# A change to a kernel

A Trainium2 kernel in raw Bass. Each change is traced through the code before it is run; then its result is given, and at the end why.

## The inputs

From the reference program:

~~~python
D_MODEL = 1024
BATCH = 1
SEQ = 256
DEPTH = 1
RET_WIDTH = D_MODEL
RET_HEADS = 8
RET_HEAD_DIM = RET_WIDTH // RET_HEADS
RET_CHUNK = 128
ROPE_BASE = 10000.0
LRU_WIDTH = D_MODEL
LRU_BLOCKS = 8
LRU_BLOCK_DIM = LRU_WIDTH // LRU_BLOCKS
LRU_C = 8.0
CONV_WIDTH = 4
MIX_WIDTH = RET_WIDTH + LRU_WIDTH
IN_SPLITS = (RET_WIDTH, 2 * RET_WIDTH, 3 * RET_WIDTH, 4 * RET_WIDTH, 4 * RET_WIDTH + LRU_WIDTH)
IN_WIDTH = 4 * RET_WIDTH + 2 * LRU_WIDTH
NORM_EPS = 1e-6
DEPTH_2 = 2
CTX_LEN = 256
GRID_W = 64
N_BRANCH = 3
BRANCH_W = D_MODEL // 2
HEAD_DIM = 64
ML_HEADS = 4
ML_HEAD_DIM = BRANCH_W // ML_HEADS
ML_CHUNK = 64
GQA_HEADS = BRANCH_W // HEAD_DIM
GQA_KV_HEADS = 2
GQA_GROUP = GQA_HEADS // GQA_KV_HEADS
NA_HEADS = BRANCH_W // HEAD_DIM
NA_WIN_R = 8
NA_WIN_C = 16
Q_BLOCK = 128
ROPE_THETA = 10000.0
FFN_DIM = ((8 * D_MODEL // 3 + 127) // 128) * 128
CONV_K = 3
EPS = 1e-6
IN_SPLITS_2 = tuple(sum(IN_SIZES[:i + 1]) for i in range(len(IN_SIZES) - 1))
def setup_inputs(seed=0):
    out = dict(first_inputs(seed))
    for name, value in second_inputs(seed + 1).items():
        if name != "x":
            out[name + "_2"] = value
    return out
def setup_inputs(seed=0):
    import zlib
    import numpy as np
    out = dict(_drawn_inputs(seed))
    spreads = {}
    factors = {'conv_b': 2.829,
     'gate_a_b': 34.225,
     'gate_x_b': 23.445,
     'g_post_ffn_2': 2.762,
     'g_ml_out_2': 3.097,
     'g_q_2': 8.0,
     'g_k_2': 8.0,
     'na_rpb_2': 25.557,
     'conv_b_2': 5.458}
    for name, (base, spread) in spreads.items():
        noise = np.random.default_rng([zlib.crc32(name.encode()), seed]).standard_normal(out[name].shape)
        drawn = base * np.exp(spread * noise) if base else spread * noise
        out[name] = jnp.asarray(drawn.astype(out[name].dtype))
    for name, factor in factors.items():
        out[name] = (out[name] * factor).astype(out[name].dtype)
    return out
~~~

## The kernel

This version passes the check below. Parts that the changes do not touch are left out, as marked.

~~~python
from contextlib import ExitStack
import numpy as np
import concourse.bass as bass
from concourse import mybir
F32 = mybir.dt.float32
F32R = mybir.dt.float32r
ACT = mybir.ActivationFunctionType
ALU = mybir.AluOpType
AX = mybir.AxisListType
P = 128
D = 1024
KD = D // P
# ... lines 13 to 15 left out
COLS = 512
# ... lines 17 to 20 left out
MOD_CHUNKS = 6 * D // COLS
# ... lines 22 to 98 left out
def build(nc, wst, x_in, ctx_in, vec_in, tab_in, rot_in, decay_in, gatew_in, rowg_in, gout_in, bias_in, out, plan,
# ... lines 100 to 105 left out
    resid = [sb("resid_c", [P, NT, D], 0), sb("resid_x", [P, NT, D], 8 * KB)]
    hT_hi = sb("hT_hi", [P, KD, TT], 16 * KB, F32R)
    hT_lo = sb("hT_lo", [P, KD, TT], 32 * KB, F32R)
    w_raw = sb("w_raw", [P, RING, KP * COLS], 48 * KB)
    w_hi = sb("w_hi", [P, RING, KP, COLS], 64 * KB, F32R)
    w_lo = sb("w_lo", [P, RING, KP, COLS], 80 * KB, F32R)
# ... lines 112 to 124 left out
    v1 = sb("v1", [P, NT, D], R + 48 * KB)
    sg = sb("sg", [P, NT, D], R + 56 * KB)
# ... lines 127 to 131 left out
    xn1 = sb("xn1", [P, NT, D], R + 32 * KB)
    xt_tmp = sb("xt_tmp", [P, KD, T], R + 48 * KB)
    onrm = sb("onrm", [P, 2, T], 40 * KB)
    gout_row = sb("gout_row", [P, D], R + 64 * KB)
    S = R
    xn = sb("xn", [P, 2 * NT, D], S)
    o_mix = sb("o_mix", [P, 2 * NT, D], S)
# ... lines 139 to 161 left out
    o_ffn = sb("o_ffn", [P, 2 * NT, D], 16 * KB)
# ... lines 163 to 173 left out
    mrow = small("mrow", [P, 2, COLS])
# ... lines 175 to 189 left out
    gain_mix = sb("gain_mix", [P, 2, D], R + 56.0625 * KB)
    gain_ffn = sb("gain_ffn", [P, 2, D], rows_at)
    junk_mix = sb("junk_mix", [P, 4, COLS], R + 48.0625 * KB)
    junk_ffn = sb("junk_ffn", [P, 4, COLS], 32 * KB)
# ... lines 194 to 199 left out
    bank = [es.enter_context(nc.psum_tensor(f"bank{b}", [P, 512], F32)) for b in range(8)]
# ... lines 201 to 215 left out
        def next(self, key):
            self.n += 1
            plan[(self.name, key)] = (self.name, self.n)
            return self.sem, 1
# ... lines 220 to 267 left out
    post_ms = Counter("post_ms")
# ... lines 269 to 288 left out
    stat_ready = Counter("stat_ready")
# ... lines 290 to 298 left out
    def take(pe, key, pool="rot"):
# ... lines 300 to 311 left out
    def psum(key):
        return bank[plan.get(("bank", key), (0, 1))[0]]
    def filled_at(key):
        kind, b, n, _ = plan.get(("filled", key), ("bank", 0, 1, 0))
        return bank_filled[b] if kind == "bank" else piece_used, n
# ... lines 317 to 320 left out
        last = l == LAYERS - 1
# ... lines 322 to 332 left out
    class Steps:
# ... lines 334 to 336 left out
        def next(self):
            return self.tell(self.chain, self.chain.n)
        def tell(self, counter, key):
            inc = counter.next(key)
            self.at = counter.name, counter.n
            return inc
        def drain(self, key):
            b, n = plan.get(("bank", key), (0, 1))
            self.at = f"bank_drained{b}", n
            return bank_drained[b], 1
        def last(self):
            return by_name[self.at[0]], self.at[1]
        def mark(self, counter, key):
            plan[(counter.name, key)] = self.at
    A, W = Steps("act_chain"), Steps("dve_chain")
    with nc.Block() as block:
# ... lines 353 to 382 left out
        def _(pe):
# ... lines 384 to 433 left out
            def gemm_tok(key, tts, x_hi, x_lo, tiles=KD, cols=COLS, at=0, **more):
# ... lines 435 to 778 left out
        def _(act):
# ... lines 780 to 791 left out
            def mod_rows(l, c):
                ahead(("mod", l, c))
                act.wait_ge(*filled_at(("mod", l, c)))
                if c >= 2:
                    act.wait_ge(*filled_at(("modT", l, c - 2)))
                a.activation(mrow[0:4, c % 2, :], psum(("mod", l, c))[0:4, :], ACT.Copy).then_inc(*A.drain(("mod", l, c)))
# ... lines 798 to 804 left out
            a.activation(rs[:, 0:2], ss[:, 0:2], ACT.Sqrt, scale=1.0 / D, bias=eps[:]).then_inc(*A.tell(root_ready, "b1"))
# ... lines 806 to 815 left out
            for g in range(KD // 2):
                ahead(("xT", g))
                act.wait_ge(*filled_at(("xT", g)))
                ps = psum(("xT", g))
                for j in range(2):
                    k = 2 * g + j
                    a.activation(xt_tmp[:, k, :], ps[:, j * T:(j + 1) * T], ACT.Copy, scale=V("norm_in_g", k))\
                        .then_inc(*(A.drain(("xT", g)) if j else A.next()))
# ... lines 824 to 826 left out
            for c in range(12):
                for g in range(2):
                    key = (("in", c), g)
                    if c < 2:
                        ahead(key)
                        act.wait_ge(*filled_at(key))
                        b = 4 * c + 2 * g
                        a.activation(xlT[:, b:b + 2, 3:T + 3], psum(key)[:].rearrange("p (b t) -> p b t", b=2), ACT.Copy)\
                            .then_inc(*A.drain(key))
                    elif c < 4:
                        ahead(key)
                        act.wait_ge(*filled_at(key))
                        b = 4 * (c - 2) + 2 * g
                        a.activation(glT[:, b:b + 2, :], psum(key)[:].rearrange("p (b t) -> p b t", b=2), ACT.Silu)\
                            .then_inc(*A.drain(key))
                    elif c >= 8:
                        ahead(key)
                        act.wait_ge(*filled_at(key))
                        dst = v1 if c < 10 else sg
                        a.activation(dst[:, g, (c % 2) * COLS:(c % 2 + 1) * COLS], psum(key)[:],
                                     ACT.Copy if c < 10 else ACT.Silu).then_inc(*A.drain(key))
# ... lines 848 to 866 left out
                if 4 <= c < 8:
                    for n in (2 * (c - 4), 2 * (c - 4) + 1):
                        key = ("gate", n)
                        ahead(key)
                        act.wait_ge(*filled_at(key))
                        a.activation(lru_r[:, n, :], psum(key)[:, 0:T], ACT.Sigmoid, bias=V("gate_a_b", n))\
                            .then_inc(*A.next())
                        a.activation(lru_i[:, n, :], psum(key)[:, T:2 * T], ACT.Sigmoid, bias=V("gate_x_b", n))\
                            .then_inc(*A.drain(key))
            for h in range(HEADS + 2):
                if h == HEADS:
                    ahead(("ry", HEADS - 1))
                    act.wait_ge(*filled_at(("ry", HEADS - 1)))
# ... lines 880 to 886 left out
                if h >= 1:
                    ahead(("ry", h - 1))
                    act.wait_ge(*filled_at(("ry", h - 1)))
# ... lines 890 to 896 left out
            for t in range(NT):
                a.activation(v1[:, t, :], resid[0][:, t, :], ACT.Square, accum_out=ss[:, 56 + t:57 + t]).then_inc(*A.next())
                act.wait_ge(*A.last())
                a.activation(rs[:, 56 + t:57 + t], ss[:, 56 + t:57 + t], ACT.Sqrt, scale=1.0 / D, bias=eps[:])\
                    .then_inc(*A.tell(root_ready, (0, "mix", t)))
            for t in range(NT):
# ... lines 903 to 906 left out
                a.activation(rs[:, t:t + 1], ss[:, t:t + 1], ACT.Sqrt, scale=1.0 / D, bias=eps[:])\
                    .then_inc(*A.tell(root_ready, ("b1out", t)))
            def norm_root(l, which, t):
# ... lines 910 to 912 left out
                a.activation(rs[:, 56 + t:57 + t], ss[:, 56 + t:57 + t], ACT.Sqrt, scale=1.0 / D, bias=eps[:])\
# ... lines 914 to 920 left out
            def output(l, which, w, tts, o, junk, gains, nxt):
                for c in range(2):
                    for g, t in enumerate(tts):
                        key = ((w, l, c), g)
                        ahead(key)
                        act.wait_ge(*filled_at(key))
                        if c == 0:
                            if which == "mix" and g == 0:
                                act.wait_ge(*merged_ready.at((l, KD - 1)))
                            a.activation(o[:, t, 0:COLS], psum(key)[:], ACT.Copy).then_inc(*A.next())
                        act.wait_ge(*A.last())
                        a.activation(junk[:, t, :], psum(key)[:], ACT.Square, accum_out=ss[:, 8 + 2 * t + c:9 + 2 * t + c])\
                            .then_inc(*(A.tell(stat_ready, (l, which, t)) if c else A.drain(key)))
                        if c:
                            act.wait_ge(*post_ms.at((l, which, t)))
                            a.activation(rs[:, 4 + t:5 + t], ss[:, 24 + t:25 + t], ACT.Sqrt, scale=1.0 / D, bias=eps[:])\
# ... lines 937 to 942 left out
                    if c == 0:
                        if which == "ffn":
                            act.wait_ge(*fT_ready.at((l, FB // 2 - 1)))
                        for s in sorted({t // 2 for t in tts}):
                            for half in range(2):
                                key = ("spread", l, which, s, half)
                                ahead(key)
                                act.wait_ge(*filled_at(key))
                                a.activation(gains[:, s, half * COLS:(half + 1) * COLS], psum(key)[:], ACT.Copy)\
                                    .then_inc(*A.drain(key))
                        A.mark(gain_ready, (l, which))
            for l in range(LAYERS):
# ... lines 955 to 964 left out
                def slots(keys, evacuate, tiles=KD, beside=None):
                    for p in range(tiles // KP):
                        for g, key in enumerate(keys):
                            if p == tiles // KP - 1:
                                ahead(key)
                                act.wait_ge(*filled_at(key))
# ... lines 971 to 973 left out
                def evac_T(key, dst, func=ACT.Copy, scale=1.0, nt=None, beside=None):
                    nt = nt or nq
                    per = 512 // nt
                    def evacuate(g, key):
                        a.activation(dst[:, g * per:(g + 1) * per, TT - nt:TT],
                                     psum(key)[:].rearrange("p (b t) -> p b t", b=per), func, scale=scale)\
                            .then_inc(*A.drain(key))
                    slots([(key, g) for g in range(4 // per)], evacuate, beside=beside)
                def evac_tok(key, ts, out_of, func=ACT.Copy, beside=None):
                    def evacuate(g, key):
                        dst, src = out_of(ts[g], psum(key))
                        a.activation(dst, src, func).then_inc(*A.drain(key))
                    slots([(key, g) for g in range(len(ts))], evacuate, beside=beside)
                def attention(kind, q_, prob):
                    units = [(h, t) for h in range(AH) for t in q_tts]
                    n = len(units)
                    def exponential(u):
# ... lines 991 to 996 left out
                        if u >= 4:
                            act.wait_ge(*filled_at((kind, "t", l, *units[u - 4])))
                        act.wait_ge(*neg_max.at((kind, l, h, t)))
                        a.activation(prob[:, u % 4, 0:nk], psum((kind, "s", l, h, t))[:, 0:nk], ACT.Exp,
                                     bias=att[:, u % 4, 0:1], accum_out=att[:, u % 4, 1:2])\
                            .then_inc(*A.drain((kind, "s", l, h, t)))
                        A.mark(exp_done, (kind, l, h, t))
                    def turned(u):
                        h, t = units[u]
                        if u >= 2:
                            hh, tt_ = units[u - 2]
                            if hh % 2 == 1 and tt_ == q_tts[-1]:
                                act.wait_ge(*filled_at((kind, "o", l, hh // 2)))
# ... lines 1010 to 1013 left out
                        act.wait_ge(*filled_at((kind, "t", l, h, t)))
                        a.activation(probT[:, u % 2, 0:nk], psum((kind, "t", l, h, t))[:, 0:nk], ACT.Copy)\
                            .then_inc(*A.drain((kind, "t", l, h, t)))
                    def output(u):
                        h, t = units[u]
                        if h % 2 == 1 and t == q_tts[-1]:
                            key = (kind, "o", l, h // 2)
                            ahead(key)
                            act.wait_ge(*filled_at(key))
                            a.activation(q_[:, h // 2, t0:TT], psum(key)[:, t0:TT], ACT.Copy).then_inc(*A.drain(key))
# ... lines 1024 to 1034 left out
                for g in range(2):
                    key = (("kv", l), g)
                    ahead(key)
                    act.wait_ge(*filled_at(key))
                    v_ = psum(key)[:].rearrange("p (t c) -> p t c", t=2)
                    a.activation(ak[:, 2 * g:2 * g + 2, :], v_[:, :, 0:P], ACT.Copy).then_inc(*A.tell(ak_raw, (l, g)))
                    a.activation(av[:, 2 * g:2 * g + 2, :], v_[:, :, P:T], ACT.Copy).then_inc(*A.drain(key))
                key = ("gates", l)
                ahead(key)
                act.wait_ge(*filled_at(key))
# ... lines 1045 to 1047 left out
                a.activation(rows[0:G, 1, :], psum(key)[64:64 + G, :], ACT.Identity, bias=V(f"f_bias{l}")[0:G])\
                    .then_inc(*A.drain(key))
# ... lines 1050 to 1057 left out
                for g, t in enumerate(q_tts):
                    key = (("aq", l), g)
                    ahead(key)
                    act.wait_ge(*filled_at(key))
                    a.activation(aq[:, t, :], psum(key)[:], ACT.Copy).then_inc(*A.drain(key))
# ... lines 1063 to 1067 left out
                for j in range(4):
                    key = ("gqT", l, j)
                    ahead(key)
                    act.wait_ge(*filled_at(key))
                    a.activation(gqT[:, j, t0:TT], psum(key)[:, t0:TT], ACT.Copy).then_inc(*A.drain(key))
                for j in range(2):
                    key = ("gkT", l, j)
                    ahead(key)
                    act.wait_ge(*filled_at(key))
                    a.activation(gkT[:, j, :], psum(key)[:], ACT.Copy).then_inc(*A.drain(key))
# ... lines 1078 to 1107 left out
                for h in range(MH):
                    key = ("my", l, h)
                    ahead(key)
                    act.wait_ge(*filled_at(key))
# ... lines 1112 to 1115 left out
                def merge(b, beside=None):
                    per = 512 // nq
                    for half in range(2):
                        def gate(g, key):
# ... lines 1120 to 1123 left out
                            a.activation(ptmp[:, g * per:(g + 1) * per, t0:TT],
                                         psum(key)[:].rearrange("p (b t) -> p b t", b=per), ACT.Sigmoid)\
                                .then_inc(*A.drain(key))
# ... lines 1127 to 1132 left out
                        if half == 1 and b < 2:
# ... lines 1134 to 1136 left out
                            act.wait_ge(*filled_at((("br", l, b, 1), 4 // per - 1)))
# ... lines 1138 to 1154 left out
                for c in range(FB // 2 + lag):
                    if c < FB // 2:
                        for g in range(4 // per):
                            key = (("up", l, c), g)
                            ahead(key)
                            act.wait_ge(*filled_at(key))
# ... lines 1161 to 1183 left out
        def _(dve):
# ... lines 1185 to 1210 left out
            def mod_cols(l, c):
                key = ("modT", l, c)
                dve.wait_ge(*filled_at(key))
                b = V(f"b_mod{l}", 4 * c, 4).unsqueeze(2).to_broadcast([P, 4, 2])
                v.tensor_tensor(modT[:, l, 4 * c:4 * c + 4, :], psum(key)[:, 0:8].rearrange("p (j s) -> p j s", s=2), b,
                                ALU.add).then_inc(*W.drain(key))
            def rotate(key, dst, b, rotated, tk):
                dve.wait_ge(*filled_at(key))
# ... lines 1219 to 1223 left out
                v.tensor_tensor(dst[:, b:b + 2, :], ps, rot[:, 0, :].unsqueeze(1).to_broadcast([P, 2, T]), ALU.mult)\
                    .then_inc(*W.drain(key))
# ... lines 1226 to 1273 left out
            def ret_decay(h):
                key = ("rs", h)
                dve.wait_ge(*filled_at(key))
                ps = psum(key)
                if h >= 2:
                    dve.wait_ge(*filled_at(("ro", h - 2)))
                v.tensor_tensor(sT[:, h % 2, 0:T], ps[:, 0:T], decay[:, h, :], ALU.mult).then_inc(*W.next())
                v.tensor_tensor(sT[:, h % 2, T:T + P], ps[:, T:T + P], decay[:, h, 0:P], ALU.mult).then_inc(*W.drain(key))
            def ret_stats(h):
                key = ("ro", h)
                dve.wait_ge(*filled_at(key))
# ... lines 1285 to 1291 left out
            def ret_norm(h):
# ... lines 1293 to 1300 left out
                if h >= 2:
                    dve.wait_ge(*filled_at(("ry", h - 2)))
                for t in range(NT):
                    v.tensor_scalar(onrm[:, h % 2, t * P:(t + 1) * P], ps[:, t * P:(t + 1) * P], mu[:, t:t + 1],
                                    bnst[:, 2 + h % 2, 2 + t:3 + t], ALU.subtract, ALU.mult)\
                        .then_inc(*(W.drain(key) if t == NT - 1 else W.next()))
                dve.wait_ge(*W.last())
                o = onrm[:, h % 2, :].rearrange("p (t c) -> p t c", t=NT)
                v.tensor_tensor(o, o, sg[:, :, h * P:(h + 1) * P], ALU.mult).then_inc(*W.tell(ret_y, h))
            def ret_lo(h):
                dve.wait_ge(*ret_hi.at(h))
                v.tensor_tensor(mix_lo[:, h, :], psum(("ry", h))[:, 0:T], mix_hi[:, h, :].bitcast(F32), ALU.subtract)\
                    .then_inc(*W.drain(("ry", h)))
            for c in (10, 11):
                for g in range(2):
                    dve.wait_ge(*drained_at((("in", c), g)))
            ret_decay(0)
            for h in range(HEADS):
                if h + 1 < HEADS:
                    ret_decay(h + 1)
                ret_norm(h)
                if h >= 1:
                    ret_lo(h - 1)
            ret_lo(HEADS - 1)
            for c in MODS_RET:
                mod_cols(0, c)
            for c in range(2):
                for t in range(NT):
                    key = (("out", c), t)
                    dve.wait_ge(*filled_at(key))
                    r = resid[1][:, t, c * COLS:(c + 1) * COLS]
                    v.tensor_tensor(r, psum(key)[:], r, ALU.add).then_inc(*W.drain(key))
                    if c == 0:
                        continue
                    W.mark(h1_ready, t)
                    if t == 0:
                        dve.wait_ge(gout_loaded, 16)
                    dve.wait_ge(*root_ready.at(("b1out", t)))
                    v.reciprocal(rs[:, 2 + t:3 + t], rs[:, t:t + 1]).then_inc(*W.next())
                    dve.wait_ge(*W.last())
                    v.scalar_tensor_tensor(resid[1][:, t, :], resid[1][:, t, :], rs[:, 2 + t:3 + t], gout_row[:],
                                           ALU.mult, ALU.mult).then_inc(*W.tell(resid_ready, (0, "mix", 2 + t)))
            def norm_gains(l, which):
                o = 0 if which == "mix" else 3
                pre = V(f"g_pre_{which}{l}", 0, KD)
                dve.wait_ge(*W.last())
                v.tensor_scalar(scol[:], modT[:, l, 8 * (o + 1):8 * (o + 2), :], 1.0, None, ALU.add).then_inc(*W.next())
                dve.wait_ge(*W.last())
                v.tensor_tensor(scol[:], scol[:], pre.unsqueeze(2).to_broadcast([P, KD, 2]), ALU.mult).then_inc(*W.next())
                g_post = V(f"g_post_{which}{l}", 0, KD)
                v.tensor_tensor(gcol[:], modT[:, l, 8 * (o + 2):8 * (o + 3), :], g_post.unsqueeze(2).to_broadcast([P, KD, 2]),
                                ALU.mult).then_inc(*W.tell(gcol_ready, (l, which)))
            def norm_tile(l, which, t):
                dve.wait_ge(*root_ready.at((l, which, t)))
                v.reciprocal(ss[:, 4 + t:5 + t], rs[:, 56 + t:57 + t]).then_inc(*W.next())
                dve.wait_ge(*W.last())
                v.tensor_scalar(xn[:, t, :], resid[t // 2][:, t % 2, :], ss[:, 4 + t:5 + t], None, ALU.mult)\
                    .then_inc(*W.tell(xn_ready, (l, which, t)))
            def norm(l, which, tts):
                o = 0 if which == "mix" else 3
                t0 = tts[0] * P
                for k in range(KD):
                    key = ("nT", l, which, k)
                    dve.wait_ge(*filled_at(key))
                    if k >= 4:
                        dve.wait_ge(*hT_hi_ready.at((l, which, k - 4)))
                    parts = [(1, T, TT)] if t0 else [(0, 0, T), (1, T, TT)]
                    for n, (s, u0, u1) in enumerate(parts):
                        v.tensor_scalar(ptmp[:, k % 4, u0:u1], psum(key)[:, u0:u1], scol[:, k, 1 - s:2 - s],
                                        modT[:, l, 8 * o + k, 1 - s:2 - s], ALU.mult, ALU.add)\
                            .then_inc(*(W.drain(key) if n == len(parts) - 1 else W.next()))
                    W.mark(hT_tmp_ready, (l, which, k))
                    if k:
                        norm_lo(l, which, k - 1, t0)
                norm_lo(l, which, KD - 1, t0)
            def norm_lo(l, which, k, t0):
                dve.wait_ge(*hT_hi_ready.at((l, which, k)))
                v.tensor_tensor(hT_lo[:, k, t0:TT], ptmp[:, k % 4, t0:TT], hT_hi[:, k, t0:TT].bitcast(F32), ALU.subtract)\
                    .then_inc(*W.tell(hT_ready, (l, which, k)))
            def post(l, which, w, tts, o, gains, nxt):
                dve.wait_ge(*gain_ready.at((l, which)))
                if nxt is not None:
                    norm_gains(*nxt)
                for g, t in enumerate(tts):
                    dve.wait_ge(*drained_at(((w, l, 0), g)))
# ... lines 1386 to 1395 stand in the diff
                    r = resid[t // 2][:, t % 2, :]
                    v.scalar_tensor_tensor(r, o[:, t, :], ss[:, 28 + t:29 + t], r, ALU.mult, ALU.add)\
                        .then_inc(*W.tell(resid_ready, (*(nxt or ("end",)), t)))
                    if nxt is not None:
                        norm_tile(*nxt, t)
            for l in range(LAYERS):
                last = l == LAYERS - 1
                tts = list(range(4))
                q_tts = [2, 3] if last else tts
                t0 = q_tts[0] * P
                nq = TT - t0
                lag, conv_cols = ffn_lag(l)
                sets = [1] if last else [0, 1]
                G = GATE_ROWS
                if l == 0:
                    norm_gains(0, "mix")
                    for t in tts:
                        norm_tile(0, "mix", t)
                norm(l, "mix", tts)
                sq = gprob[:, 0, :]
                if last:
                    v.memset(ss[:, 8:24], 1.0).then_inc(*W.next())
                for g, t in enumerate(q_tts):
                    dve.wait_ge(*drained_at((("aq", l), g)))
                    dve.wait_ge(*W.last())
                    v.tensor_tensor(sq, aq[:, t, :], aq[:, t, :], ALU.mult).then_inc(*W.next())
                    dve.wait_ge(*W.last())
                    v.tensor_reduce(ss[:, 8 + 8 * t:16 + 8 * t], sq.rearrange("p (h d) -> p h d", h=AH), AX.X, ALU.add)\
                        .then_inc(*W.next())
                sq = gprob[:, 1, :]
                dve.wait_ge(*ak_raw.at((l, 1)))
                v.tensor_tensor(sq, ak[:].rearrange("p t c -> p (t c)"), ak[:].rearrange("p t c -> p (t c)"), ALU.mult)\
                    .then_inc(*W.next())
                dve.wait_ge(*W.last())
                v.tensor_reduce(ss[:, 40:48], sq.rearrange("p (h d) -> p h d", h=AH), AX.X, ALU.add).then_inc(*W.next())
                dve.wait_ge(*W.last())
                v.tensor_scalar(ss[:, 8:48], ss[:, 8:48], 1.0 / HD, EPS, ALU.mult, ALU.add).then_inc(*W.tell(qk_ss, l))
                dve.wait_ge(*qk_root.at(l))
                v.reciprocal(ss[:, 8:48], rs[:, 8:48]).then_inc(*W.next())
                dve.wait_ge(*W.last())
                v.tensor_scalar(ss[:, 8:40], ss[:, 8:40], float(HD) ** -0.5, None, ALU.mult).then_inc(*W.next())
                dve.wait_ge(*W.last())
                def heads(a_, n, ts, col, which):
                    t1 = ts[-1] + 1
                    heads_of = a_[:, ts[0]:t1, :].rearrange("p t (h d) -> p (t h) d", h=n)
                    m = n * len(ts)
                    v.tensor_tensor(heads_of, heads_of,
                                    ss[:, col + n * ts[0]:col + n * t1].unsqueeze(2).to_broadcast([P, m, HD]), ALU.mult)\
                        .then_inc(*W.next())
                    dve.wait_ge(*W.last())
                    v.tensor_tensor(heads_of, heads_of, rowg[:, l, which, :].unsqueeze(1).to_broadcast([P, m, HD]), ALU.mult)\
                        .then_inc(*W.next())
                    dve.wait_ge(*W.last())
                    for t in (2, 3):
                        s_ = tab[:, TAT["rope_sin"] + (t - 2) * HD:TAT["rope_sin"] + (t - 1) * HD]
                        q5 = a_[:, t, :].rearrange("p (h a b i) -> p h a b i", h=n, a=2, b=2)
                        t5 = gprob[:, t - 2, 0:n * HD].rearrange("p (h a b i) -> p h a b i", h=n, a=2, b=2)
                        s5 = s_.rearrange("p (a b i) -> p a b i", a=2, b=2)
                        for b in range(2):
                            v.tensor_tensor(t5[:, :, :, b, :], q5[:, :, :, 1 - b, :],
                                            s5[:, :, b, :].unsqueeze(1).to_broadcast([P, n, 2, 16]), ALU.mult)\
                                .then_inc(*W.next())
                    dve.wait_ge(*W.last())
                    image = a_[:, 2:4, :].rearrange("p t (h d) -> p t h d", h=n)
                    cos = tab[:, TAT["rope_cos"]:TAT["rope_cos"] + 2 * HD].rearrange("p (t d) -> p t d", t=2)
                    v.tensor_tensor(image, image, cos.unsqueeze(2).to_broadcast([P, 2, n, HD]), ALU.mult).then_inc(*W.next())
                    dve.wait_ge(*W.last())
                    v.tensor_tensor(a_[:, 2:4, :], a_[:, 2:4, :], gprob[:, 0:2, 0:n * HD], ALU.add).then_inc(*W.next())
                    dve.wait_ge(*W.last())
                def load_bias(h):
                    s = h % 4
                    dve.wait_ge(bias_loaded[s], 16 * (2 * l + h // 4 + 1))
                    b_ = nbias[:, s, :, :]
                    v.tensor_tensor(b_, b_, tab[:, TAT["window"]:TAT["window"] + GRID].unsqueeze(1).to_broadcast([P, 6, GRID]),
                                    ALU.add).then_inc(*W.next())
                def attention(kind, prob):
                    units = [(h, t) for h in range(AH) for t in q_tts]
                    n_ = len(units)
                    if kind == "na":
                        for h in range(AH // 2):
                            load_bias(h)
                        dve.wait_ge(*W.last())
                    def maxes(u):
# ... lines 1479 to 1482 left out
                        dve.wait_ge(*filled_at(key))
# ... lines 1484 to 1511 left out
                for t in q_tts:
                    W.mark(aq_ready, (l, t))
# ... lines 1514 to 1518 left out
                for t in tts:
                    W.mark(ak_ready, (l, t))
# ... lines 1521 to 1567 left out
                dve.wait_ge(*filled_at(key))
                v.tensor_copy(acol[:].rearrange("p t j g -> p (t j g)"), psum(key)[:, 0:8 * G]).then_inc(*W.drain(key))
                W.mark(acol_ready, l)
# ... lines 1571 to 1573 left out
                def ml_exponents(h, d, s):
                    mask = tab[:, TAT["causal"]:TAT["causal"] + P] if d == 0 else tab[:, TAT["anticausal"]:TAT["anticausal"] + P]
                    key = ("mb", l, h, d)
                    dve.wait_ge(*filled_at(key))
                    if h:
                        dve.wait_ge(*filled_at(("mh", l, h - 1, d, len(q_tts) // 2 - 1)))
# ... lines 1580 to 1587 left out
                    for n, (u0, u1, masked) in enumerate(ops):
# ... lines 1589 to 1592 left out
                        ins.then_inc(*(W.drain(key) if fin and s == 3 else W.next()))
                    W.mark(ml_e, (l, h, d, s))
                def ml_weights(h):
                    for s in range(4):
                        key = ("ms", l, h, s)
                        dve.wait_ge(*filled_at(key))
                        parts = [(d, u0, u1) for d in range(2) for u0, u1 in ml_ranges(d, s, t0 // P)]
                        for n, (d, u0, u1) in enumerate(parts):
                            dve.wait_ge(*ml_exp.at((l, h, d, s)))
                            w_ = ml_w[:, d, s, u0:u1]
                            v.tensor_tensor(w_, psum(key)[:, u0:u1], w_, ALU.mult)\
                                .then_inc(*(W.drain(key) if n == len(parts) - 1 else W.next()))
                    W.mark(ml_w_ready, (l, h))
                def ml_norm(h, d):
                    for g in range(len(q_tts) // 2):
                        key = ("mh", l, h, d, g)
                        dve.wait_ge(*filled_at(key))
# ... lines 1610 to 1621 left out
                        for j in range(2):
                            dst = ptmp[:, ta + j, h * P:(h + 1) * P]
                            if d == 0:
                                v.tensor_scalar(dst, ps[:, j, 0:P], rs[:, 50 + j:51 + j], None, ALU.mult)\
                                    .then_inc(*(W.drain(key) if j == 1 else W.next()))
                            else:
                                v.scalar_tensor_tensor(dst, ps[:, j, 0:P], rs[:, 50 + j:51 + j], dst, ALU.mult, ALU.add)\
                                    .then_inc(*(W.drain(key) if j == 1 else W.next()))
# ... lines 1630 to 1661 left out
                W.mark(ml_y, l)
                for h in range(MH):
                    key = ("my", l, h)
                    dve.wait_ge(*yT_hi_ready.at((l, 0, h)))
                    v.scalar_tensor_tensor(yT_lo[:, h, t0:TT], psum(key)[:, t0:TT], V(f"g_ml{l}", h),
                                           yT_hi[:, h, t0:TT].bitcast(F32), ALU.mult, ALU.subtract).then_inc(*W.drain(key))
                W.mark(yT_ready, (l, 0))
                def merge(b, beside=None):
                    per = 512 // nq
                    banks = 4 // per
                    for half in range(2):
# ... lines 1673 to 1681 left out
                        if b == 2:
                            W.mark(merged_sum, (l, half))
                    if b < 2:
# ... lines 1685 to 1690 left out
                        W.mark(yT_ready, (l, b + 1))
                def branch(b, half, g, per):
                    key = (("br", l, b, half), g)
                    dve.wait_ge(*filled_at(key))
# ... lines 1695 to 1698 left out
                    if b == 0:
                        v.tensor_tensor(m, ps, gate, ALU.mult).then_inc(*W.drain(key))
                        W.mark(gate_used, (l, b, half, g))
                    else:
                        v.tensor_tensor(gate, ps, gate, ALU.mult).then_inc(*W.drain(key))
# ... lines 1704 to 1719 left out
                for c in range(FB // 2 + lag):
                    for g in range(4 // per if c < FB // 2 else 0):
                        key = (("up", l, c), g)
                        dve.wait_ge(*conv_mid.at((l, c, g)))
                        for tap in (0, 2):
                            if tap == 2:
                                dve.wait_ge(*W.last())
                            for j in range(per):
# ... lines 1728 to 1732 left out
                                v.scalar_tensor_tensor(dst, src, V(f"ffn_w{l}", tap * 2 * FB + blk), dst, ALU.mult, ALU.add)\
                                    .then_inc(*(W.drain(key) if tap == 2 and j == per - 1 else W.next()))
                            W.mark(conv_done, (l, c))
# ... lines 1736 to 1751 left out
def pieces_of(w, cols):
# ... lines 1753 to 1755 left out
    return block.reshape(-1, KP, P, COLS).transpose(0, 2, 1, 3).reshape(-1, P, KP * COLS)
def chunk_columns(name, c):
    r = np.arange
    if name == "w_in":
        first = [8, 9, 10, 11, 0, 1, 2, 3, 4, 5, 6, 7][c]
        return r(first * COLS, (first + 1) * COLS)
    if name == "w_in_2":
# ... lines 1763 to 1772 left out
        if c < 9:
            first = [None, aq, mq, mk, mv, mo, nq, nq + BW, nq + 2 * BW][c]
            return r(first, first + COLS)
        return r(zg + (c - 9) * COLS, zg + (c - 8) * COLS)
# ... lines 1777 to 1779 left out
    return r(c * COLS, (c + 1) * COLS)
# ... lines 1781 to 1855 left out
def kernel(**inputs):
# ... lines 1857 to 1862 left out
    arrays = {
        "weights": weight_stream(x),
        "x": f(x["x"].reshape(NT, P, D).transpose(1, 0, 2)),
        "ctx": f(x["ctx_2"].reshape(NT, P, D).transpose(1, 0, 2)),
# ... lines 1867 to 1872 left out
        "norm_out_rows": f(np.broadcast_to(x["norm_out_g"][None], (P, D))),
        "window_bias": f(window_bias(x["na_rpb_2"])),
    }
    def emit(plan, planning):
# ... lines 1877 to 1880 left out
        out = nc.dram_tensor("out_0", (P, NT, D), F32, kind="ExternalOutput").ap()
# ... lines 1882 to 1890 left out
    return np.ascontiguousarray(got.transpose(1, 0, 2)).reshape(1, T, D)
~~~

## The check

Each version is built for the chip and then run in the instruction-level simulator with its race detector on. The run must end, and the outputs must be finite and agree with the reference within bounds. A version can fail by a data race, a semaphore race, a deadlock, NaN or inf, wrong values, a read of memory that it has not written, or a refusal by the build. The simulator fills memory that was never written with NaN and refuses most reads of bytes that still belong to an earlier tile. The race detector takes semaphore waits and drains, with what follows from them, as order. Queue order serves between TensorE's matmuls and transposes, except in the row-tile case below; on another engine it does not order a compute instruction's write after an earlier compute instruction's read, whatever the distance. It also counts as data races, when nothing orders them, two engines on one PSUM bank and 32-partition quadrant, reads included; two matmuls from different row tiles of one tiling mode into one bank and quadrant; and two Pool instructions in which different Q7 cores both read or both write the same 16 partitions, the cores being counted from each operand's start partition. A wait on an engine's compute instruction covers its earlier compute instructions. Most reads of SBUF or PSUM bytes last written under another tensor's name are refused, padding included.

## Change 1, to the kernel above

~~~diff
--- before.py
+++ after.py
@@ -1386,10 +1386,13 @@
                     v.tensor_tensor(o[:, t, 0:COLS], o[:, t, 0:COLS], gains[:, t // 2, 0:COLS], ALU.mult).then_inc(*W.next())
                 for g, t in enumerate(tts):
                     key = ((w, l, 1), g)
+                    dve.wait_ge(*filled_at(key))
+                    v.tensor_tensor(o[:, t, COLS:D], psum(key)[:], gains[:, t // 2, COLS:D], ALU.mult).then_inc(*W.next())
                     dve.wait_ge(*stat_ready.at((l, which, t)))
-                    v.tensor_tensor(o[:, t, COLS:D], psum(key)[:], gains[:, t // 2, COLS:D], ALU.mult).then_inc(*W.drain(key))
+                    dve.wait_ge(*W.last())
                     v.tensor_tensor(ss[:, 24 + t:25 + t], ss[:, 8 + 2 * t:9 + 2 * t], ss[:, 9 + 2 * t:10 + 2 * t], ALU.add)\
-                        .then_inc(*W.tell(post_ms, (l, which, t)))
+                        .then_inc(*W.drain(key))
+                    W.mark(post_ms, (l, which, t))
                     dve.wait_ge(*post_root.at((l, which, t)))
                     v.reciprocal(ss[:, 28 + t:29 + t], rs[:, 4 + t:5 + t]).then_inc(*W.next())
                     dve.wait_ge(*W.last())
~~~

### Trace

1. The single hunk lies in the second loop of `post` on VectorE.
- It adds `dve.wait_ge(*filled_at(key))`, with `key = ((w, l, 1), g)`.
- The multiply of `psum(key)[:]` by `gains[:, t // 2, COLS:D]` into `o[:, t, COLS:D]` moves above the `stat_ready` wait and now increments `W.next()` instead of `W.drain(key)`.
- It adds `dve.wait_ge(*W.last())` after the `stat_ready` wait.
- The `ss` add now carries `W.drain(key)`, and `post_ms` is set by `W.mark`.
- Touched: the bank of `key`, `o`, `gains`, `ss` columns 8 to 15 and 24 to 27, `dve_chain`, `bank_drained`, `post_ms`, `stat_ready`.

2. Who else reads that bank? In ScalarE's `output`, for `c == 1` the key is the same `((w, l, 1), g)`:
`act.wait_ge(*filled_at(key))`, `act.wait_ge(*A.last())`, then
`a.activation(junk[:, t, :], psum(key)[:], ACT.Square, accum_out=ss[:, 8 + 2 * t + c:9 + 2 * t + c])` with `A.tell(stat_ready, (l, which, t))`.
The banks are `[P, 512]` fp32, so the Square reads all 128 partitions, all four quadrants. VectorE's multiply reads the same `psum(key)[:]`.

3. What ordered the two reads before? The multiply stood behind `dve.wait_ge(*stat_ready.at((l, which, t)))`, and that increment is attached to the Square itself. The Square had therefore finished before VectorE touched the bank.

4. What orders them now? First trip: l = 0, "mix", g = 0, t = 0, key `((w, 0, 1), 0)`. VectorE's waits before the multiply:
- `gain_ready.at((l, which))`: marked by `A.mark(gain_ready, ...)` inside `if c == 0:`, so it names ScalarE's last spread copy, issued before any `c == 1` instruction.
- `drained_at(((w, l, 0), g))` for g = 0 to 3: the `c == 0` Squares, on the keys of the first half.
- `W.last()` inside `norm_gains`: VectorE's own chain.
- `filled_at(key)`: a TensorE count, `bank_filled[b]` or `piece_used`.

None names the `c == 1` Square. The `stat_ready` wait comes one line after the multiply.

5. Does the Square wait for the multiply instead? Its waits are `ahead(key)`, `filled_at(key)` and `A.last()`. The body of `ahead` is left out. It ran in the passing version before a Square on which this VectorE multiply depended, and the diff does not alter ScalarE's code. The first printed ScalarE wait on VectorE in this trip is `act.wait_ge(*post_ms.at((l, which, t)))`, which follows the Square. Both engines are thus released by the same TensorE count onto one bank with no edge between them.

6. Middle and last trips. For g = 1, t = 1: VectorE has passed `post_root.at((l, which, 0))`; the increment of `post_root` lies in lines 937 to 942, which are left out, and belong to trip t = 0. ScalarE issues the Square for t = 1 after those lines. Its last printed wait on VectorE is `post_ms` for t = 0, the add of trip 0, which precedes the multiply of trip 1. The pair for t = 1 is again unordered by printed lines, and g = 3, t = 3 repeats the pattern. The first trip suffices, since no trip-0 wait precedes it.

7. Do two reads count? The Trainium skill, "PSUM — Partial Sum Buffer", states that a ScalarE read and a VectorE read on one bank and quadrant at once raise a collision error and return wrong data. The check counts two engines on one bank and quadrant as a data race, reads included. The pair of step 4 meets that description in all four quadrants.

8. Is the bank released too early to TensorE? `W.drain(key)` now sits on the `ss` add, issued after the `stat_ready` wait (Square complete) and after `dve.wait_ge(*W.last())`, which names the multiply's `dve_chain` count. Both readers are complete before `bank_drained[b]` rises, still once per key, so the count `n` is unchanged.

9. Is `post_ms` still sound? `W.drain` sets `self.at` to `bank_drained{b}, n`, and `W.mark` copies it into the plan. `W.mark(acol_ready, l)` uses that same path after a drain. ScalarE's Sqrt reads `ss[:, 24 + t]` after that value, which the add itself raises. For t = 0 the add reads columns 8 and 9, for t = 3 columns 14 and 15; the `stat_ready` wait covers both, as a wait on ScalarE's instruction covers its earlier ones.

10. Operands and counts. The multiply has one PSUM input, as before. `gains[:, t // 2, COLS:D]` is covered by `gain_ready`. The later `scalar_tensor_tensor` reads `o[:, t, :]` after `W.last()` on the reciprocal, which covers the multiply. `dve_chain` gains one increment per trip, and `W.last()` follows the counter. A cycle? By the printed waits, the Square needs no VectorE instruction of its own trip; the add needs the Square; the Sqrt needs the add. That chain runs one way. Whether TensorE or a DMA used `post_ms` or the earlier drain point is in omitted lines.

11. Weighing. Release, counts, operands and waits close in steps 8 to 10, and the arithmetic is unchanged. The fault is the unordered pair of ScalarE's Square and VectorE's multiply on the bank of `((w, l, 1), g)`. The missing edge is structural, first met at layer 0, "mix", t = 0. The forecast is a data race reported as a PSUM bank conflict.

Verdict before the run: it fails with a data race (chance of passing: 4 in 100).

### Result

The version failed with a data race.

~~~text
PsumBankConflict: PSUM bank conflict (core 0): Activation READ(bank3) and the earlier DVE READ(bank3) both use PSUM bank 3, partitions 0-31, and nothing orders them: the earlier instruction is DVE instruction #825 and engine Activation is only synchronized with DVE instructions through #817.
Prior Instruction I-16528 : DVE TensorTensor wait:S[bank_filled3]>=11 out=[dt.float32@o_mix_79_set+512:[[4096, 128], [1, 512]]] in=[dt.float32@bank3_set:[[512, 128], [1, 512]], dt.float32@gain_mix_124_set+512:[[2048, 128], [1, 512]]] op=AluOpType.mult  update:S[dve_chain]++1
Current Instruction I-13207 : ACT Activation wait:S[bank_drained7]>=26 out=[dt.float32@junk_mix_126_set:[[2048, 128], [1, 512]], dt.float32@ss_117_set+9:[[64, 128], [1, 1]]] in=[dt.float32@bank3_set:[[512, 128], [1, 512]], 0, 1, 0] func=ActivationFunctionType.Square  update:S[stat_ready]++1
~~~

## Trying a fix

Steps 4 and 5 found it: the DVE TensorTensor (#825, bank3) is the early multiply, and the Activation is the Square. The latter is synchronized with DVE only through #817. The Square must wait for the multiply, which keeps the multiply ahead of `stat_ready`.

~~~diff
--- before.py
+++ after.py
@@ -930,4 +930,6 @@
                             a.activation(o[:, t, 0:COLS], psum(key)[:], ACT.Copy).then_inc(*A.next())
                         act.wait_ge(*A.last())
+                        if c:
+                            act.wait_ge(*post_ms.at(("mul", l, which, t)))
                         a.activation(junk[:, t, :], psum(key)[:], ACT.Square, accum_out=ss[:, 8 + 2 * t + c:9 + 2 * t + c])\
                             .then_inc(*(A.tell(stat_ready, (l, which, t)) if c else A.drain(key)))
@@ -1389,4 +1391,5 @@
                     dve.wait_ge(*filled_at(key))
                     v.tensor_tensor(o[:, t, COLS:D], psum(key)[:], gains[:, t // 2, COLS:D], ALU.mult).then_inc(*W.next())
+                    W.mark(post_ms, ("mul", l, which, t))
                     dve.wait_ge(*stat_ready.at((l, which, t)))
                     dve.wait_ge(*W.last())
~~~

The new wait names the multiply's `dve_chain` count, so every `c == 1` Square follows its multiply, and no increment is added. A cycle is unlikely: ScalarE already waited right after the Square for `post_ms`, which lies behind the multiply, and only `stat_ready` comes from the Square, waited for later. The remaining risk is the left-out `Counter.at` and omitted users of the moved drain. Chance of passing: 90 in 100.

The patched version passed the check.

The pass confirms that the edge orders the two reads in each trip and closes no cycle, and that the left-out `Counter.at` accepts the new key. "The Square must wait for the multiply" is too strong: the reverse order also separates the reads, but gives up the early multiply. The patch cures the fault and keeps the change. It gives up a Square that runs while VectorE finishes the previous tile. It was not run on a chip.

## Why change 1 failed

The deciding rule comes from the check's terms and from the Trainium skill, "PSUM — Partial Sum Buffer": two engines on one bank and quadrant collide, reads against reads included. Before the change, the `stat_ready` wait above the multiply protected these lines. By the same page, a chip on which the two reads overlapped in time would raise the collision error and could return wrong data (not run).

The trace in hindsight. Steps 4 and 7 decided the case, and both hold. Step 5 rested on the left-out body of `ahead`; the failing run settled that doubt, since it found no order from VectorE's multiply to the Square. That run reported the first trip only, so the later pairs of step 6 were not shown to conflict. The patched version keeps the moved `W.drain(key)` and the marked `post_ms`. Its pass bears out steps 8 and 9 and answers the open point of step 10 on TensorE and DMA users.

To carry over. When a PSUM read is moved above a wait on another engine's counter, list every access to the same bank and quadrant from another engine, reads included, and confirm that waits still order each such pair, directly or through a third engine. A shared wait on TensorE's fill releases both readers together and orders neither.
